# A change to a kernel

A Trainium2 kernel in Tile. Each change is traced through the code before it is run; then its result is given, and at the end why.

## The inputs

From the reference program:

~~~python
D_MODEL = 1024
BATCH = 1
SEQ = 512
DEPTH = 2
CHUNK = 64
QBLOCK = 128
HEAD_DIM = 64
HEADS_A = 8
HEADS_B = 8
WIDTH_A = HEADS_A * HEAD_DIM
WIDTH_B = HEADS_B * HEAD_DIM
D_MIX = WIDTH_A + WIDTH_B
IDX_HEADS = 8
IDX_DIM = 64
TOPK_MAX = 256
N_BUCKETS = 32
MAX_DISTANCE = 128
ALPHA = (2.0 * DEPTH) ** 0.25
DN_BETA = (8.0 * DEPTH) ** -0.25
LN_EPS = 1e-5
SPLIT_SIZES = (WIDTH_A, WIDTH_A, WIDTH_A, WIDTH_A,
               WIDTH_B, WIDTH_B, WIDTH_B, WIDTH_B,
               IDX_HEADS * IDX_DIM, IDX_DIM, IDX_HEADS)
N_IN = int(sum(SPLIT_SIZES))
SPLIT_POINTS = tuple(int(v) for v in np.cumsum(SPLIT_SIZES)[:-1])
V_COLS = ((2 * WIDTH_A, 3 * WIDTH_A), (4 * WIDTH_A + 2 * WIDTH_B, 4 * WIDTH_A + 3 * WIDTH_B))
kernel_name = "hybrid_stickbreak_dsa_deepnorm"
_drawn_inputs = setup_inputs
def setup_inputs(seed: int = 0) -> dict:
    key = jax.random.key(seed)
    k_x, k_in, k_out, k_g, k_b, k_rb = jax.random.split(key, 6)
    x = jax.random.normal(k_x, (BATCH, SEQ, D_MODEL), jnp.float32)
    col_scale = np.ones((N_IN,), np.float32)
    for lo, hi in V_COLS:
        col_scale[lo:hi] = DN_BETA
    w_in = (jax.random.normal(k_in, (DEPTH, D_MODEL, N_IN), jnp.float32)
            * (D_MODEL ** -0.5) * jnp.asarray(col_scale))
    w_out = jax.random.normal(k_out, (DEPTH, D_MIX, D_MODEL), jnp.float32) * (D_MIX ** -0.5) * DN_BETA
    ln_g = 1.0 + 0.02 * jax.random.normal(k_g, (DEPTH, D_MODEL), jnp.float32)
    ln_b = 0.02 * jax.random.normal(k_b, (DEPTH, D_MODEL), jnp.float32)
    rel_bias = 0.5 * jax.random.normal(k_rb, (N_BUCKETS, HEADS_B), jnp.float32)
    return {"x": x, "w_in": w_in, "w_out": w_out, "ln_g": ln_g, "ln_b": ln_b,
            "rel_bias": rel_bias}
def setup_inputs(seed=0):
    import zlib
    import numpy as np
    out = dict(_drawn_inputs(seed))
    spreads = {}
    factors = {'rel_bias': 6.778}
    for name, (base, spread) in spreads.items():
        noise = np.random.default_rng([zlib.crc32(name.encode()), seed]).standard_normal(out[name].shape)
        drawn = base * np.exp(spread * noise) if base else spread * noise
        out[name] = __import__('jax').numpy.asarray(drawn.astype(out[name].dtype))
    for name, factor in factors.items():
        out[name] = (out[name] * factor).astype(out[name].dtype)
    return out
~~~

## The kernel

This version passes the check below.

~~~python
import math
from contextlib import ExitStack
import numpy as np
import concourse.bass as bass
import concourse.tile as tile
from concourse import mybir
from concourse._compat import with_exitstack
from concourse.masks import make_identity
F32 = mybir.dt.float32
F32R = mybir.dt.float32r
BF16 = mybir.dt.bfloat16
AF = mybir.ActivationFunctionType
ALU = mybir.AluOpType
P = 128
D = 1024
S = 512
DEPTH = 2
KC = D // P
NTB = S // P
HD = 64
W256 = 256
TOPK = 128
N_BUCKETS = 32
MAX_DISTANCE = 128
ALPHA = (2.0 * DEPTH) ** 0.25
LN_EPS = 1e-5
SCALE = 1.0 / math.sqrt(HD)
NREL = 640
MASKED = -1.0e30
INADMISSIBLE = -1.0e38
TAKEN = -3.0e38
COL = {
    "A": {"q": 0, "k": 512, "v": 1024, "g": 1536},
    "B": {"q": 2048, "k": 2560, "v": 3072, "g": 3584},
}
GROUPS = [("A", 0), ("A", 1), ("B", 0), ("B", 1)]
UNITS = [("I", 0, "q"), ("I", 1, "q")]
UNITS += [("A", 0, c) for c in "kqvg"]
UNITS += [("A", 1, c) for c in "vkqg"]
UNITS += [("B", 0, c) for c in "vkqg"] + [("B", 1, "g")]
UNITS += [("B", 1, c) for c in "vkq"]
def unit_col(u):
    kind, i, c = u
    return (4096 if kind == "I" else COL[kind][c]) + i * W256
def t5_bucket(rel):
    half = N_BUCKETS // 2
    max_exact = half // 2
    ret = np.where(rel > 0, half, 0)
    n = np.abs(rel)
    edges = [8, 12, 16, 23, 32, 46, 64, 91]
    large = max_exact - 1 + sum((n >= e).astype(np.int64) for e in edges)
    return ret + np.where(n < max_exact, n, large)
@with_exitstack
def tile_hybrid(ctx: ExitStack, tc: tile.TileContext, xt, x, w_in, w_ki, w_out, ln_g, ln_b, rel_bias, onehot, out, depth=DEPTH):
    nc = tc.nc
    V, A, G, T = nc.vector, nc.scalar, nc.gpsimd, nc.tensor
    const = ctx.enter_context(tc.tile_pool(name="const", bufs=1))
    big = ctx.enter_context(tc.tile_pool(name="big", bufs=1))
    wp = ctx.enter_context(tc.tile_pool(name="wp", bufs=3))
    qp = ctx.enter_context(tc.tile_pool(name="qp", bufs=3))
    kp = ctx.enter_context(tc.tile_pool(name="kp", bufs=3))
    vp = ctx.enter_context(tc.tile_pool(name="vp", bufs=2))
    gp = ctx.enter_context(tc.tile_pool(name="gp", bufs=2))
    wk = ctx.enter_context(tc.tile_pool(name="wk", bufs=4))
    sm = ctx.enter_context(tc.tile_pool(name="sm", bufs=4))
    PS = bass.MemoryType.PSUM
    ppj = ctx.enter_context(tc.tile_pool(name="ppj", bufs=2, space=PS))
    pz = ctx.enter_context(tc.tile_pool(name="pz", bufs=2, space=PS))
    ptr = ctx.enter_context(tc.tile_pool(name="ptr", bufs=2, space=PS))
    po = ctx.enter_context(tc.tile_pool(name="po", bufs=2, space=PS))
    dp = ctx.enter_context(tc.tile_pool(name="dp", bufs=1, space=bass.MemoryType.DRAM))
    XH = big.tile([P, NTB, KC, P], F32R, name="XH")
    XL = big.tile([P, NTB, KC, P], F32R, name="XL")
    XN = big.tile([P, NTB, D], F32, name="XN")
    M = big.tile([P, 8, S], F32, name="M")
    AT = [[big.tile([P, 13 * P], F32R, name=f"AT{i}{j}") for j in range(2)] for i in range(2)]
    OM = [big.tile([P, S + 1], F32, name=f"OM{i}") for i in range(3)]
    mask = [const.tile([P, P * (b + 1)], BF16, name=f"mask{b}") for b in range(NTB)]
    scores = [None] + [big.tile([P, P * (b + 1)], F32, name=f"scores{b}") for b in range(1, NTB)]
    def at_block(t, sb, q0, nq):
        o = sb * 384 + q0 * P
        return t[:, o : o + nq * P]
    ident = const.tile([P, P], F32, name="ident")
    make_identity(nc, ident)
    identb = const.tile([P, P], BF16, name="identb")
    V.tensor_copy(identb, ident)
    tri = const.tile([P, P], BF16, name="tri")
    G.memset(tri, 0.0)
    G.affine_select(out=tri, in_=tri, compare_op=ALU.is_gt, fill=MASKED, base=0, pattern=[[-1, P]], channel_multiplier=1)
    V.memset(mask[0], 0.0)
    V.memset(mask[0][0:64, 64:P], MASKED)
    mhalf = const.tile([P, 1], F32, name="mhalf")
    V.memset(mhalf, -0.5)
    for t in OM:
        V.memset(t[:, S : S + 1], 1.0)
    for i in range(2):
        for j in range(2):
            V.memset(at_block(AT[i][j], 3, 2, 1).bitcast(F32), 0.0)
    def split(hi, lo, src, hi_engine=None, lo_engine=None):
        if hi_engine is V:
            V.tensor_copy(hi, src)
        else:
            A.activation(hi, src, AF.Copy)
        (lo_engine or V).tensor_tensor(lo, src, hi, ALU.subtract)
    class Stream:
        def __init__(self, specs):
            self.specs, self.done = specs, {}
        def prep(self, i):
            if i >= len(self.specs) or i in self.done:
                return
            src, n = self.specs[i]
            raw = wp.tile([P, 1024], F32, tag="raw", name=f"raw{i}")
            nc.sync.dma_start(raw[:, :n], src)
            hi = wp.tile([P, 1024], F32R, tag="whi", name=f"whi{i}")
            lo = wp.tile([P, 1024], F32R, tag="wlo", name=f"wlo{i}")
            split(hi[:, :n], lo[:, :n], raw[:, :n], lo_engine=G)
            self.done[i] = (hi, lo)
        def get(self, i):
            self.prep(i)
            self.prep(i + 1)
            return self.done[i]
    specs, index = [], {}
    for l in range(depth):
        for c in range(2):
            index[l, "ki", c] = len(specs)
            specs.append((w_ki[l, c], 4 * 72))
        for u, unit in enumerate(UNITS):
            for c in range(2):
                index[l, unit, c] = len(specs)
                specs.append((w_in[l, u, c], 1024))
        for part, mts in ((1, (0, 1, 2)), (2, (3,))):
            for half in range(2):
                for mt in mts:
                    index[l, "o", half, mt] = len(specs)
                    specs.append((w_out[l, half, mt], 1024))
    stream = Stream(specs)
    xraw = [wp.tile([P, 1024], F32, tag="raw", name=f"xraw{tb}") for tb in range(NTB)]
    for tb in range(NTB):
        nc.sync.dma_start(xraw[tb], xt[tb])
        split(XH[:, tb].rearrange("p a b -> p (a b)"), XL[:, tb].rearrange("p a b -> p (a b)"), xraw[tb])
    oh = kp.tile([P, 4, S], F32, tag="k", name="oh").rearrange("p a b -> p (a b)")
    f_sb = oh[:8, 1024 : 1024 + NREL]
    oh = oh[:N_BUCKETS, :NREL]
    nc.scalar.dma_start(oh, onehot)
    rb = const.tile([N_BUCKETS, 8], F32, name="rb")
    nc.scalar.dma_start(rb, rel_bias)
    f_dram = dp.tile([8, NREL], F32, name="f_dram")
    for c0, c1 in ((0, 512), (512, NREL)):
        pf = pz.tile([P, S], F32, tag="z", name="pf")
        T.matmul(pf[:8, : c1 - c0], rb, oh[:, c0:c1], start=True, stop=True)
        A.activation(f_sb[:, c0:c1], pf[:8, : c1 - c0], AF.Copy, scale=1.0 / SCALE)
    nc.scalar.dma_start(f_dram, f_sb)
    for tb in range(NTB):
        nc.scalar.dma_start(XN[:, tb], x[tb * P : (tb + 1) * P, :])
    def mm3(o, whi, wlo, kc, toks, first, last, swap=False):
        xh, xl = XH[:, toks, kc, :], XL[:, toks, kc, :]
        o = o.rearrange("p (a b) -> p a b", b=P)
        T.matmul(o, whi, xh, start=first, stop=False)
        T.matmul(o, whi, xl, start=False, stop=False)
        T.matmul(o, wlo, xh, start=False, stop=last)
    def project_t(l, key, ncols, evac, halves=1):
        chunks = [(c, min(c + P, ncols)) for c in range(0, ncols, P)]
        acc = [ppj.tile([P, S], F32, tag="pj", name=f"pj{c}") for c in range(len(chunks))]
        for h in range(2):
            whi, wlo = stream.get(index[l, *key, h])
            whi = whi[:, : 4 * ncols].rearrange("p (a b) -> p a b", a=4)
            wlo = wlo[:, : 4 * ncols].rearrange("p (a b) -> p a b", a=4)
            for c, (c0, c1) in enumerate(chunks):
                for k in range(4):
                    mm3(acc[c][: c1 - c0], whi[:, k, c0:c1], wlo[:, k, c0:c1], 4 * h + k, slice(0, NTB), h == 0 and k == 0, h == 1 and k == 3)
                if h == 1:
                    evac(c, acc[c])
    def twin(dst, src):
        nc.sync.dma_start(dst.bitcast(F32), src.bitcast(F32))
    def evac_q(tiles):
        def f(c, p):
            q = tiles[c]
            A.activation(q[0:64, 0, :], p[0:64], AF.Copy)
            A.activation(q[64:128, 1, :], p[64:128], AF.Copy)
            V.tensor_tensor(q[64:128, 0, :], p[0:64], q[0:64, 0, :], ALU.subtract)
            V.tensor_tensor(q[0:64, 1, :], p[64:128], q[64:128, 1, :], ALU.subtract)
        return f
    def evac_k(tiles):
        def f(c, p):
            k = tiles[c]
            A.activation(k[0:64, 0, :], p[0:64], AF.Copy)
            A.activation(k[64:128, 2, :], p[64:128], AF.Copy)
            V.tensor_tensor(k[0:64, 1, :], p[0:64], k[0:64, 0, :], ALU.subtract)
            V.tensor_tensor(k[64:128, 3, :], p[64:128], k[64:128, 2, :], ALU.subtract)
            twin(k[64:128, 0:2, :], k[0:64, 0:2, :])
            twin(k[0:64, 2:4, :], k[64:128, 2:4, :])
        return f
    def evac_g(pair0):
        def f(c, p):
            s = wk.tile([P, S], F32, tag="w", name="sig")
            A.activation(s, p, AF.Sigmoid)
            V.tensor_tensor(M[:, pair0 + c, :], p, s, ALU.mult)
        return f
    def project_v(l, unit, vt):
        hl = [stream.get(index[l, unit, h]) for h in range(2)]
        vv = vt.rearrange("p t (a r) -> p t a r", r=256)
        for tb in range(NTB):
            acc = ppj.tile([P, S], F32, tag="pj", name="pjv")[:, :W256]
            for kc in range(KC):
                whi, wlo = (t[:, (kc % 4) * W256 : (kc % 4 + 1) * W256] for t in hl[kc // 4])
                T.matmul(acc, XH[:, tb, kc, :], whi, start=kc == 0, stop=False)
                T.matmul(acc, XL[:, tb, kc, :], whi, start=False, stop=False)
                T.matmul(acc, XH[:, tb, kc, :], wlo, start=False, stop=kc == KC - 1)
            src = acc.rearrange("p (a r d) -> p a r d", r=2, d=HD)
            for r in range(2):
                hi = vv[:, tb, :, 192 * r : 192 * r + HD]
                lo = vv[:, tb, :, HD + HD * r : 2 * HD + HD * r]
                A.activation(hi, src[:, :, r, :], AF.Copy)
                V.tensor_tensor(lo, src[:, :, r, :], hi, ALU.subtract)
    def qk(q, slot, k, ks, qb, n):
        lhs = q[:, slot, qb * P : (qb + 1) * P]
        return [(lhs, k[:, ks, :n]), (lhs, k[:, ks + 1, :n])]
    def indexer_pair(pair, q, k, absw, sgn):
        for s in range(2):
            h = 2 * pair + s
            for qb in range(1, NTB):
                n = P * (qb + 1)
                z = pz.tile([P, S], F32, tag="z", name="zi")
                ops = qk(q, s, k, 0, qb, n)
                for i, (a, b) in enumerate(ops):
                    T.matmul(z[:, :n], a, b, start=i == 0, stop=i == 1)
                r = wk.tile([P, S], F32, tag="w", name="relu")
                A.activation(r[:, :n], z[:, :n], AF.Relu, scale=absw[:, qb, h : h + 1])
                if h == 0:
                    V.tensor_scalar(scores[qb], r[:, :n], sgn[:, qb, h : h + 1], None, ALU.mult)
                else:
                    V.scalar_tensor_tensor(scores[qb], r[:, :n], sgn[:, qb, h : h + 1], scores[qb], op0=ALU.mult, op1=ALU.add)
                if h == 7:
                    V.memset(scores[qb][0:64, n - 64 : n], INADMISSIBLE)
    def topk_round(qb):
        m8 = sm.tile([P, 8], F32, tag=f"m8{qb}", name="m8", bufs=2)
        V.max(m8, scores[qb])
        V.match_replace(scores[qb], m8, scores[qb], TAKEN)
    def make_mask(qb):
        V.tensor_scalar(mask[qb], scores[qb], -2.0e38, MASKED, ALU.is_gt, ALU.mult)
    at_turn = [0]
    om_turn = [0]
    def transposed(a, qb, at):
        n = P * (qb + 1)
        tr = ptr.tile([P, S], F32, tag="tr", name="tr")
        for sb in range(qb + 1):
            T.transpose(tr[:, sb * P : (sb + 1) * P], a[:, sb * P : (sb + 1) * P], ident)
        src = tr[:, :n].rearrange("p (s c) -> p s c", c=P)
        dst = []
        for t in at:
            base = t[:, qb * P : qb * P + P]
            dst.append(bass.AP(tensor=base.tensor, offset=base.offset, ap=[list(base.ap[0]), [384, qb + 1], [1, P]]))
        A.activation(dst[0], src, AF.Copy)
        V.tensor_tensor(dst[1], src, dst[0], ALU.subtract)
    def head_a(slot, q, k, ks, at):
        for qb in range(NTB):
            n = P * (qb + 1)
            nn = max(n, 256)
            z = pz.tile([P, S], F32, tag="z", name="za")
            (a, b), (c, d) = qk(q, slot, k, ks, qb, nn)
            T.matmul(z[:, :nn], a, b, start=True, stop=False)
            T.matmul(z[:, n - P : n], identb, tri, start=False, stop=False, skip_group_check=True)
            T.matmul(z[:, :nn], c, d, start=False, stop=True)
            om = OM[om_turn[0] % 3]
            om_turn[0] += 1
            be = wk.tile([P, S], F32, tag="w", name="be")
            A.activation(om[:, S - n : S], z[:, :n], AF.Sigmoid, scale=-SCALE)
            A.activation(be[:, :n], z[:, :n], AF.Sigmoid, scale=SCALE)
            rev = om[:, S - n : S][:, ::-1]
            V.tensor_tensor_scan(rev, rev, rev, 1.0, ALU.mult, ALU.min)
            V.tensor_tensor(be[:, :n], be[:, :n], om[:, S + 1 - n : S + 1], ALU.mult)
            transposed(be, qb, at)
    def head_b(h, slot, q, k, ks, at):
        g = gp.tile([P, S], F32, tag="g", name="gbias")
        base = f_dram[h : h + 1, 0:S]
        nc.sync.dma_start(g, bass.AP(tensor=base.tensor, offset=base.offset, ap=[[1, P], [1, S]]))
        mn = sm.tile([P, NTB], F32, tag="mn", name="mn")
        sums = sm.tile([P, NTB], F32, tag="sums", name="sums")
        rec = sm.tile([P, NTB], F32, tag="rec", name="rec")
        for qb in range(NTB):
            n = P * (qb + 1)
            nn = max(n, 256)
            z = pz.tile([P, S], F32, tag="z", name="zb")
            (a, b), (c, d) = qk(q, slot, k, ks, qb, nn)
            T.matmul(z[:, :nn], a, b, start=True, stop=False)
            T.matmul(z[:, :n], identb, mask[qb], start=False, stop=False, skip_group_check=True)
            T.matmul(z[:, :nn], c, d, start=False, stop=True)
            p = wk.tile([P, S], F32, tag="w", name="p")
            V.tensor_tensor_reduce(out=p[:, :n], in0=z[:, :n], in1=g[:, :n][:, ::-1], scale=-SCALE, scalar=3.0e38, op0=ALU.add, op1=ALU.min, accum_out=mn[:, qb : qb + 1])
            A.activation(p[:, :n], p[:, :n], AF.Exp, bias=mn[:, qb : qb + 1], scale=-1.0, accum_out=sums[:, qb : qb + 1])
            V.reciprocal(rec[:, qb : qb + 1], sums[:, qb : qb + 1])
            V.tensor_scalar(p[:, :n], p[:, :n], rec[:, qb : qb + 1], None, ALU.mult)
            transposed(p, qb, at)
    def av(o, vt, hh, at):
        first = True
        for sb, q0 in ((0, 0), (1, 1), (2, 2), (3, 2)):
            for j in range(2):
                nq = NTB - q0
                T.matmul(o[:, q0 * P :], vt[:, sb, hh * P : (hh + 1) * P], at_block(at[j], sb, q0, nq), start=first, stop=sb == 3 and j == 1)
                first = False
    def mix(pair, s, o):
        hi, lo = (slice(0, 64), slice(64, 128)) if s == 0 else (slice(64, 128), slice(0, 64))
        t = wk.tile([P, S], F32, tag="w", name="mixt")
        A.activation(t[hi], o[lo], AF.Copy)
        V.tensor_tensor(t[hi], o[hi], t[hi], ALU.add)
        G.tensor_tensor(M[hi, pair, :], M[hi, pair, :], t[hi], ALU.mult)
    def attention(kind, pair, s, q, k, vt, vh):
        at = AT[at_turn[0] % 2]
        at_turn[0] += 1
        if kind == "A":
            head_a(s, q, k, 2 * s, at)
        else:
            head_b(2 * (pair - 4) + s, s, q, k, 2 * s, at)
        o = po.tile([P, S], F32, tag="o", name="o")
        av(o, vt, vh, at)
        mix(pair, s, o)
    for l in range(depth):
        last_layer = l == depth - 1
        ki = kp.tile([P, 4, S], F32R, tag="k", name="ki")
        wt = wk.tile([P, S], F32, tag="w", name="wt")
        absw = sm.tile([P, NTB, 8], F32, tag="absw", name="absw", bufs=1)
        sgn = sm.tile([P, NTB, 8], F32, tag="sgn", name="sgn", bufs=1)
        def evac_ki(c, p):
            A.activation(ki[0:64, 0, :], p[0:64], AF.Copy)
            V.tensor_tensor(ki[0:64, 1, :], p[0:64], ki[0:64, 0, :], ALU.subtract)
            twin(ki[64:128, 0:2, :], ki[0:64, 0:2, :])
            V.tensor_copy(wt[64:72], p[64:72])
            tw = ptr.tile([P, S], F32, tag="tr", name="tw")
            for tb in range(NTB):
                T.transpose(tw[:, tb * 8 : (tb + 1) * 8], wt[64:72, tb * P : (tb + 1) * P], ident[64:72, 64:72])
            tv = tw[:, : NTB * 8].rearrange("p (a b) -> p a b", b=8)
            V.tensor_scalar(sgn, tv, 0.0, 2.0, ALU.is_ge, ALU.mult)
            V.tensor_scalar(sgn, sgn, -1.0, None, ALU.add)
            V.tensor_tensor(absw, tv, sgn, ALU.mult)
        project_t(l, ("ki",), 72, evac_ki)
        for u in range(2):
            qi = [qp.tile([P, 2, S], F32R, tag="q", name=f"qi{u}{c}") for c in range(2)]
            project_t(l, (("I", u, "q"),), W256, evac_q(qi))
            for c in range(2):
                indexer_pair(2 * u + c, qi[c], ki, absw, sgn)
        rounds = [qb for _ in range(TOPK // 8) for qb in range(1, NTB)]
        def topk_slice(n):
            for _ in range(n):
                if rounds:
                    topk_round(rounds.pop(0))
            if not rounds and not made[0]:
                made[0] = True
                for qb in range(1, NTB):
                    make_mask(qb)
        made = [False]
        QKV = {}
        def project(kind, i, c):
            g = (kind, i)
            if c == "v":
                QKV[g, "v"] = vp.tile([P, NTB, 4 * P], F32R, tag="v", name="vt")
                project_v(l, (kind, i, c), QKV[g, "v"])
            elif c == "g":
                project_t(l, ((kind, i, c),), W256, evac_g(2 * GROUPS.index(g)))
            else:
                pool = qp if c == "q" else kp
                tiles = [pool.tile([P, 2 if c == "q" else 4, S], F32R, tag=c, name=f"{c}t{j}") for j in range(2)]
                QKV[g, c] = tiles
                project_t(l, ((kind, i, c),), W256, (evac_q if c == "q" else evac_k)(tiles))
        todo = list(UNITS[2:])
        for _ in range(4):
            project(*todo.pop(0))
        ahead = {0: [1, 1, 1, 1], 1: [1, 1, 1, 2], 2: [1, 1, 1, 0], 3: [0, 0, 0, 0]}
        for gi, (kind, i) in enumerate(GROUPS):
            for hh in range(4):
                pair = 2 * gi + hh // 2
                attention(kind, pair, hh % 2, QKV[(kind, i), "q"][hh // 2], QKV[(kind, i), "k"][hh // 2], QKV[(kind, i), "v"], hh)
                if kind == "A":
                    topk_slice(6)
                for _ in range(ahead[gi][hh]):
                    project(*todo.pop(0))
        gb = kp.tile([P, 2, D], F32, tag="k", name="gb")
        for j, t in enumerate((ln_g, ln_b)):
            row = t[l : l + 1, :]
            nc.sync.dma_start(gb[:, j, :], bass.AP(tensor=row.tensor, offset=row.offset, ap=[[0, P], [1, D]]))
        def mix_split(pair):
            hi, lo = XH[:, :, pair, :], XL[:, :, pair, :]
            src = M[:, pair, :].rearrange("p (a b) -> p a b", b=P)
            A.activation(hi, src, AF.Copy)
            V.tensor_tensor(lo, src, hi, ALU.subtract)
        def out_project(half, mts, tb, w):
            acc = ppj.tile([P, S], F32, tag="pj", name="pjo")
            n = 0
            for mt in mts:
                for j in range(2):
                    m = 2 * mt + j
                    whi, wlo = (t[:, j * S : (j + 1) * S] for t in w[mt])
                    T.matmul(acc, XH[:, tb, m, :], whi, start=n == 0, stop=False)
                    T.matmul(acc, XL[:, tb, m, :], whi, start=False, stop=False)
                    n += 1
                    T.matmul(acc, XH[:, tb, m, :], wlo, start=False, stop=n == 2 * len(mts))
            return acc
        for pair in range(6):
            mix_split(pair)
        for half in range(2):
            w = {mt: stream.get(index[l, "o", half, mt]) for mt in range(3)}
            for tb in range(NTB):
                acc = out_project(half, range(3), tb, w)
                r = XN[:, tb, half * S : (half + 1) * S]
                V.scalar_tensor_tensor(r, r, ALPHA, acc, op0=ALU.mult, op1=ALU.add)
        for pair in (6, 7):
            mix_split(pair)
        w = [{3: stream.get(index[l, "o", half, 3])} for half in range(2)]
        for tb in range(NTB):
            stats = sm.tile([P, 2, 6], F32, tag="stats", name="stats")
            for half in range(2):
                acc = out_project(half, (3,), tb, w[half])
                r = XN[:, tb, half * S : (half + 1) * S]
                V.tensor_tensor(r, acc, r, ALU.add)
                V.bn_stats(stats[:, half, :], r)
            mv = sm.tile([P, 2], F32, tag="mv", name="mv")
            V.bn_aggr(mv, stats.rearrange("p a b -> p (a b)"))
            rs = sm.tile([P, 2], F32, tag="rs", name="rs")
            V.tensor_scalar(rs[:, 1:2], mv[:, 1:2], LN_EPS, None, ALU.add)
            G.tensor_tensor(rs[:, 0:1], rs[:, 1:2], mhalf, ALU.pow)
            nb = sm.tile([P, 1], F32, tag="nb", name="nb")
            V.scalar_tensor_tensor(nb, mv[:, 0:1], -1.0, rs[:, 0:1], op0=ALU.mult, op1=ALU.mult)
            xn = XN[:, tb, :]
            A.activation(xn, xn, AF.Identity, bias=nb, scale=rs[:, 0:1])
            V.tensor_tensor(xn, xn, gb[:, 0, :], ALU.mult)
            G.tensor_tensor(xn, xn, gb[:, 1, :], ALU.add)
            if last_layer:
                nc.sync.dma_start(out[tb * P : (tb + 1) * P, :], xn)
            else:
                for c in range(2):
                    tr = ptr.tile([P, S], F32, tag="tr", name="trx")
                    for k in range(4):
                        T.transpose(tr[:, k * P : (k + 1) * P], XN[:, tb, (4 * c + k) * P : (4 * c + k + 1) * P], ident)
                    hi = XH[:, tb, 4 * c : 4 * c + 4, :].rearrange("p a b -> p (a b)")
                    lo = XL[:, tb, 4 * c : 4 * c + 4, :].rearrange("p a b -> p (a b)")
                    A.activation(hi, tr, AF.Copy)
                    V.tensor_tensor(lo, tr, hi, ALU.subtract)
def pack(inputs):
    x = np.asarray(inputs["x"])[0]
    w_in, w_out = np.asarray(inputs["w_in"]), np.asarray(inputs["w_out"])
    n = w_in.shape[0]
    w = w_in.reshape(n, 2, 4, P, -1).transpose(0, 1, 3, 2, 4)
    units = np.stack([w[..., unit_col(u) : unit_col(u) + W256] for u in UNITS], axis=1)
    wo = w_out.reshape(n, 4, 2, P, 2, S).transpose(0, 4, 1, 3, 2, 5)
    rel = P - 1 - np.arange(NREL)
    onehot = (t5_bucket(rel)[None, :] == np.arange(N_BUCKETS)[:, None]).astype(np.float32)
    return {
        "xt": np.ascontiguousarray(x.reshape(NTB, P, KC, P).transpose(0, 3, 2, 1)).reshape(NTB, P, KC * P),
        "x": np.ascontiguousarray(x),
        "w_in": np.ascontiguousarray(units).reshape(n, len(UNITS), 2, P, 1024),
        "w_ki": np.ascontiguousarray(w[..., 4608:4680]).reshape(n, 2, P, 4 * 72),
        "w_out": np.ascontiguousarray(wo).reshape(n, 2, 4, P, 1024),
        "ln_g": np.ascontiguousarray(inputs["ln_g"]),
        "ln_b": np.ascontiguousarray(inputs["ln_b"]),
        "rel_bias": np.ascontiguousarray(inputs["rel_bias"]),
        "onehot": onehot,
    }
def kernel(**inputs):
    import concourse.bacc as _bacc
    import concourse.tile as _tile
    from concourse.bass_utils import run_bass_kernel_spmd as _run
    nc = _bacc.Bacc("TRN2", target_bir_lowering=False, num_devices=1)
    packed = pack(inputs)
    arrays, args = {}, []
    for name, a in packed.items():
        arrays[f"in_{name}_dram"] = a
        args.append(nc.dram_tensor(f"in_{name}_dram", a.shape, mybir.dt.from_np(a.dtype), kind="ExternalInput").ap())
    args.append(nc.dram_tensor("out_0_dram", (S, D), F32, kind="ExternalOutput").ap())
    with _tile.TileContext(nc) as tc:
        tile_hybrid(tc, *args)
    r = _run(nc, [arrays], core_ids=[0])
    return r.results[0]["out_0_dram"].reshape(1, S, D)
~~~

## The check

Each version is built for the chip and then run in the instruction-level simulator with its race detector on. The run must end, and the outputs must be finite and agree with the reference within bounds. A version can fail by a data race, a semaphore race, a deadlock, NaN or inf, wrong values, a read of memory that it has not written, or a refusal by the build. The simulator fills memory that was never written with NaN and refuses most reads of bytes that still belong to an earlier tile. Tile gives a tile its slot at its first write; tiles of one tag take their slots in the order in which the code first writes them, while other ready work may be reordered; a deadlock over slots is found when the kernel is built.

## Change 1, to the kernel above

~~~diff
--- before.py
+++ after.py
@@ -56,7 +56,7 @@
     V, A, G, T = nc.vector, nc.scalar, nc.gpsimd, nc.tensor
     const = ctx.enter_context(tc.tile_pool(name="const", bufs=1))
     big = ctx.enter_context(tc.tile_pool(name="big", bufs=1))
-    wp = ctx.enter_context(tc.tile_pool(name="wp", bufs=3))
+    wp = ctx.enter_context(tc.tile_pool(name="wp", bufs=4))
     qp = ctx.enter_context(tc.tile_pool(name="qp", bufs=3))
     kp = ctx.enter_context(tc.tile_pool(name="kp", bufs=3))
     vp = ctx.enter_context(tc.tile_pool(name="vp", bufs=2))
@@ -76,7 +76,7 @@
     AT = [[big.tile([P, 13 * P], F32R, name=f"AT{i}{j}") for j in range(2)] for i in range(2)]
     OM = [big.tile([P, S + 1], F32, name=f"OM{i}") for i in range(3)]
     mask = [const.tile([P, P * (b + 1)], BF16, name=f"mask{b}") for b in range(NTB)]
-    scores = [None] + [big.tile([P, P * (b + 1)], F32, name=f"scores{b}") for b in range(1, NTB)]
+    scores = [None] + [M[:, 3 + b, : P * (b + 1)] for b in range(1, NTB)]
     def at_block(t, sb, q0, nq):
         o = sb * 384 + q0 * P
         return t[:, o : o + nq * P]
@@ -89,8 +89,6 @@
     G.affine_select(out=tri, in_=tri, compare_op=ALU.is_gt, fill=MASKED, base=0, pattern=[[-1, P]], channel_multiplier=1)
     V.memset(mask[0], 0.0)
     V.memset(mask[0][0:64, 64:P], MASKED)
-    mhalf = const.tile([P, 1], F32, name="mhalf")
-    V.memset(mhalf, -0.5)
     for t in OM:
         V.memset(t[:, S : S + 1], 1.0)
     for i in range(2):
@@ -105,53 +103,58 @@
     class Stream:
         def __init__(self, specs):
             self.specs, self.done = specs, {}
-        def prep(self, i):
+        def prep(self, i, pieces=1):
             if i >= len(self.specs) or i in self.done:
                 return
             src, n = self.specs[i]
-            raw = wp.tile([P, 1024], F32, tag="raw", name=f"raw{i}")
-            nc.sync.dma_start(raw[:, :n], src)
+            raw = wp.tile([P, 1024], F32, tag="raw", name=f"raw{i}", bufs=2)
             hi = wp.tile([P, 1024], F32R, tag="whi", name=f"whi{i}")
             lo = wp.tile([P, 1024], F32R, tag="wlo", name=f"wlo{i}")
-            split(hi[:, :n], lo[:, :n], raw[:, :n], lo_engine=G)
+            for j in range(pieces):
+                c = slice(j * n // pieces, (j + 1) * n // pieces)
+                nc.sync.dma_start(raw[:, c], src[:, c])
+                split(hi[:, c], lo[:, c], raw[:, c], lo_engine=G)
             self.done[i] = (hi, lo)
         def get(self, i):
             self.prep(i)
             self.prep(i + 1)
             return self.done[i]
     specs, index = [], {}
+    def units(l):
+        return UNITS if l == 0 else [("A", 0, "v")] + [u for u in UNITS if u != ("A", 0, "v")]
     for l in range(depth):
-        for c in range(2):
-            index[l, "ki", c] = len(specs)
-            specs.append((w_ki[l, c], 4 * 72))
-        for u, unit in enumerate(UNITS):
+        for u, unit in enumerate(units(l)):
+            if unit == ("I", 0, "q"):
+                for c in range(2):
+                    index[l, "ki", c] = len(specs)
+                    specs.append((w_ki[l, c], 4 * 72))
             for c in range(2):
                 index[l, unit, c] = len(specs)
-                specs.append((w_in[l, u, c], 1024))
-        for part, mts in ((1, (0, 1, 2)), (2, (3,))):
-            for half in range(2):
-                for mt in mts:
-                    index[l, "o", half, mt] = len(specs)
-                    specs.append((w_out[l, half, mt], 1024))
+                specs.append((w_in[l, UNITS.index(unit), c], 1024))
+        for half in range(2):
+            for mt in range(4):
+                index[l, "o", half, mt] = len(specs)
+                specs.append((w_out[l, half, mt], 1024))
     stream = Stream(specs)
-    xraw = [wp.tile([P, 1024], F32, tag="raw", name=f"xraw{tb}") for tb in range(NTB)]
-    for tb in range(NTB):
-        nc.sync.dma_start(xraw[tb], xt[tb])
-        split(XH[:, tb].rearrange("p a b -> p (a b)"), XL[:, tb].rearrange("p a b -> p (a b)"), xraw[tb])
-    oh = kp.tile([P, 4, S], F32, tag="k", name="oh").rearrange("p a b -> p (a b)")
-    f_sb = oh[:8, 1024 : 1024 + NREL]
-    oh = oh[:N_BUCKETS, :NREL]
-    nc.scalar.dma_start(oh, onehot)
-    rb = const.tile([N_BUCKETS, 8], F32, name="rb")
-    nc.scalar.dma_start(rb, rel_bias)
+    def load_x(kc, n):
+        raw = XN.rearrange("p a b -> p (a b)")[:, kc * S : (kc + n) * S]
+        nc.sync.dma_start(raw, xt[:, kc * S : (kc + n) * S])
+        for k in range(kc, kc + n):
+            src = raw[:, (k - kc) * S : (k - kc + 1) * S].rearrange("p (a b) -> p a b", b=P)
+            split(XH[:, :, k, :], XL[:, :, k, :], src)
+    def load_bias_table():
+        oh = kp.tile([P, 4, S], F32, tag="k", name="oh").rearrange("p a b -> p (a b)")
+        f_sb = oh[:8, 1024 : 1024 + NREL]
+        oh = oh[:N_BUCKETS, :NREL]
+        nc.sync.dma_start(oh, onehot)
+        rb = const.tile([N_BUCKETS, 8], F32, name="rb")
+        nc.sync.dma_start(rb, rel_bias)
+        for c0, c1 in ((0, 512), (512, NREL)):
+            pf = pz.tile([P, S], F32, tag="z", name="pf")
+            T.matmul(pf[:8, : c1 - c0], rb, oh[:, c0:c1], start=True, stop=True)
+            A.activation(f_sb[:, c0:c1], pf[:8, : c1 - c0], AF.Copy, scale=1.0 / SCALE)
+        nc.sync.dma_start(f_dram, f_sb)
     f_dram = dp.tile([8, NREL], F32, name="f_dram")
-    for c0, c1 in ((0, 512), (512, NREL)):
-        pf = pz.tile([P, S], F32, tag="z", name="pf")
-        T.matmul(pf[:8, : c1 - c0], rb, oh[:, c0:c1], start=True, stop=True)
-        A.activation(f_sb[:, c0:c1], pf[:8, : c1 - c0], AF.Copy, scale=1.0 / SCALE)
-    nc.scalar.dma_start(f_dram, f_sb)
-    for tb in range(NTB):
-        nc.scalar.dma_start(XN[:, tb], x[tb * P : (tb + 1) * P, :])
     def mm3(o, whi, wlo, kc, toks, first, last, swap=False):
         xh, xl = XH[:, toks, kc, :], XL[:, toks, kc, :]
         o = o.rearrange("p (a b) -> p a b", b=P)
@@ -332,22 +335,6 @@
             V.tensor_scalar(sgn, tv, 0.0, 2.0, ALU.is_ge, ALU.mult)
             V.tensor_scalar(sgn, sgn, -1.0, None, ALU.add)
             V.tensor_tensor(absw, tv, sgn, ALU.mult)
-        project_t(l, ("ki",), 72, evac_ki)
-        for u in range(2):
-            qi = [qp.tile([P, 2, S], F32R, tag="q", name=f"qi{u}{c}") for c in range(2)]
-            project_t(l, (("I", u, "q"),), W256, evac_q(qi))
-            for c in range(2):
-                indexer_pair(2 * u + c, qi[c], ki, absw, sgn)
-        rounds = [qb for _ in range(TOPK // 8) for qb in range(1, NTB)]
-        def topk_slice(n):
-            for _ in range(n):
-                if rounds:
-                    topk_round(rounds.pop(0))
-            if not rounds and not made[0]:
-                made[0] = True
-                for qb in range(1, NTB):
-                    make_mask(qb)
-        made = [False]
         QKV = {}
         def project(kind, i, c):
             g = (kind, i)
@@ -361,8 +348,57 @@
                 tiles = [pool.tile([P, 2 if c == "q" else 4, S], F32R, tag=c, name=f"{c}t{j}") for j in range(2)]
                 QKV[g, c] = tiles
                 project_t(l, ((kind, i, c),), W256, (evac_q if c == "q" else evac_k)(tiles))
-        todo = list(UNITS[2:])
-        for _ in range(4):
+        todo = list(units(l))
+        qi = [qp.tile([P, 2, S], F32R, tag="q", name=f"qi0{c}") for c in range(2)]
+        if l == 0:
+            todo.pop(0)
+            k0, u0 = index[l, "ki", 0], index[l, ("I", 0, "q"), 0]
+            accs = [ppj.tile([P, S], F32, tag="pj", name=f"pjs{c}") for c in range(2)]
+            accs.append(po.tile([P, S], F32, tag="o", name="pjs2"))
+            load_x(0, 1)
+            stream.prep(k0)
+            stream.prep(u0, pieces=2)
+            load_x(1, 1)
+            load_x(2, 2)
+            stream.prep(k0 + 1)
+            stream.prep(u0 + 1, pieces=2)
+            load_x(4, 2)
+            load_x(6, 2)
+            for k in range(KC):
+                h, kk = divmod(k, 4)
+                for c, acc in enumerate(accs):
+                    t, n, o = (k0, 72, 0) if c == 0 else (u0, W256, (c - 1) * P)
+                    whi, wlo = (w[:, kk * n + o : kk * n + min(o + P, n)] for w in stream.done[t + h])
+                    mm3(acc[: min(P, n)], whi, wlo, k, slice(0, NTB), k == 0, k == KC - 1)
+            evac_ki(0, accs[0])
+            for c in range(2):
+                evac_q(qi)(c, accs[c + 1])
+        else:
+            project(*todo.pop(0))
+            todo.pop(0)
+            project_t(l, ("ki",), 72, evac_ki)
+            project_t(l, (("I", 0, "q"),), W256, evac_q(qi))
+        for u in range(2):
+            if u:
+                qi = [qp.tile([P, 2, S], F32R, tag="q", name=f"qi{u}{c}") for c in range(2)]
+                project_t(l, (todo.pop(0),), W256, evac_q(qi))
+            for c in range(2):
+                indexer_pair(2 * u + c, qi[c], ki, absw, sgn)
+        if l == 0:
+            for tb in range(NTB):
+                nc.sync.dma_start(XN[:, tb], x[tb * P : (tb + 1) * P, :])
+            load_bias_table()
+        rounds = [qb for _ in range(TOPK // 8) for qb in range(1, NTB)]
+        def topk_slice(n):
+            for _ in range(n):
+                if rounds:
+                    topk_round(rounds.pop(0))
+            if not rounds and not made[0]:
+                made[0] = True
+                for qb in range(1, NTB):
+                    make_mask(qb)
+        made = [False]
+        for _ in range(4 if l == 0 else 3):
             project(*todo.pop(0))
         ahead = {0: [1, 1, 1, 1], 1: [1, 1, 1, 2], 2: [1, 1, 1, 0], 3: [0, 0, 0, 0]}
         for gi, (kind, i) in enumerate(GROUPS):
@@ -382,7 +418,7 @@
             src = M[:, pair, :].rearrange("p (a b) -> p a b", b=P)
             A.activation(hi, src, AF.Copy)
             V.tensor_tensor(lo, src, hi, ALU.subtract)
-        def out_project(half, mts, tb, w):
+        def out_project(mts, tb, w):
             acc = ppj.tile([P, S], F32, tag="pj", name="pjo")
             n = 0
             for mt in mts:
@@ -394,35 +430,40 @@
                     n += 1
                     T.matmul(acc, XH[:, tb, m, :], wlo, start=False, stop=n == 2 * len(mts))
             return acc
+        def residual(tb, half):
+            return XN[:, tb, half * S : (half + 1) * S]
         for pair in range(6):
             mix_split(pair)
-        for half in range(2):
-            w = {mt: stream.get(index[l, "o", half, mt]) for mt in range(3)}
-            for tb in range(NTB):
-                acc = out_project(half, range(3), tb, w)
-                r = XN[:, tb, half * S : (half + 1) * S]
-                V.scalar_tensor_tensor(r, r, ALPHA, acc, op0=ALU.mult, op1=ALU.add)
+        w = {mt: stream.get(index[l, "o", 0, mt]) for mt in range(3)}
+        for tb in range(NTB):
+            acc = out_project(range(3), tb, w)
+            r = residual(tb, 0)
+            V.scalar_tensor_tensor(r, r, ALPHA, acc, op0=ALU.mult, op1=ALU.add)
         for pair in (6, 7):
             mix_split(pair)
-        w = [{3: stream.get(index[l, "o", half, 3])} for half in range(2)]
+        w = {3: stream.get(index[l, "o", 0, 3])}
+        stats = sm.tile([P, NTB, 2, 6], F32, tag="stats", name="stats", bufs=1)
         for tb in range(NTB):
-            stats = sm.tile([P, 2, 6], F32, tag="stats", name="stats")
+            acc = out_project((3,), tb, w)
+            r = residual(tb, 0)
+            V.tensor_tensor(r, acc, r, ALU.add)
+            V.bn_stats(stats[:, tb, 0, :], r)
+        w = {mt: stream.get(index[l, "o", 1, mt]) for mt in range(4)}
+        for tb in range(NTB):
+            acc = out_project(range(4), tb, w)
+            r = residual(tb, 1)
+            V.scalar_tensor_tensor(r, r, ALPHA, acc, op0=ALU.mult, op1=ALU.add)
+            V.bn_stats(stats[:, tb, 1, :], r)
+            mv = sm.tile([P, 2], F32, tag="mv", name="mv")
+            V.bn_aggr(mv, stats[:, tb].rearrange("p a b -> p (a b)"))
+            rs = sm.tile([P, 1], F32, tag="rs", name="rs")
+            G.tensor_scalar(rs, mv[:, 1:2], LN_EPS, -0.5, ALU.add, ALU.pow)
             for half in range(2):
-                acc = out_project(half, (3,), tb, w[half])
-                r = XN[:, tb, half * S : (half + 1) * S]
-                V.tensor_tensor(r, acc, r, ALU.add)
-                V.bn_stats(stats[:, half, :], r)
-            mv = sm.tile([P, 2], F32, tag="mv", name="mv")
-            V.bn_aggr(mv, stats.rearrange("p a b -> p (a b)"))
-            rs = sm.tile([P, 2], F32, tag="rs", name="rs")
-            V.tensor_scalar(rs[:, 1:2], mv[:, 1:2], LN_EPS, None, ALU.add)
-            G.tensor_tensor(rs[:, 0:1], rs[:, 1:2], mhalf, ALU.pow)
-            nb = sm.tile([P, 1], F32, tag="nb", name="nb")
-            V.scalar_tensor_tensor(nb, mv[:, 0:1], -1.0, rs[:, 0:1], op0=ALU.mult, op1=ALU.mult)
+                r = residual(tb, half)
+                c = slice(half * S, (half + 1) * S)
+                V.scalar_tensor_tensor(r, r, mv[:, 0:1], gb[:, 0, c], op0=ALU.subtract, op1=ALU.mult)
+                V.scalar_tensor_tensor(r, r, rs, gb[:, 1, c], op0=ALU.mult, op1=ALU.add)
             xn = XN[:, tb, :]
-            A.activation(xn, xn, AF.Identity, bias=nb, scale=rs[:, 0:1])
-            V.tensor_tensor(xn, xn, gb[:, 0, :], ALU.mult)
-            G.tensor_tensor(xn, xn, gb[:, 1, :], ALU.add)
             if last_layer:
                 nc.sync.dma_start(out[tb * P : (tb + 1) * P, :], xn)
             else:
@@ -444,7 +485,7 @@
     rel = P - 1 - np.arange(NREL)
     onehot = (t5_bucket(rel)[None, :] == np.arange(N_BUCKETS)[:, None]).astype(np.float32)
     return {
-        "xt": np.ascontiguousarray(x.reshape(NTB, P, KC, P).transpose(0, 3, 2, 1)).reshape(NTB, P, KC * P),
+        "xt": np.ascontiguousarray(x.reshape(S, KC, P).transpose(2, 1, 0)).reshape(P, KC * S),
         "x": np.ascontiguousarray(x),
         "w_in": np.ascontiguousarray(units).reshape(n, len(UNITS), 2, P, 1024),
         "w_ki": np.ascontiguousarray(w[..., 4608:4680]).reshape(n, 2, P, 4 * 72),
~~~

### Trace

1. The hunks in order:
 - `wp` goes to `bufs=4`.
 - `scores[b]` becomes `M[:, 3 + b, ...]`, so M rows 4, 5 and 6.
 - `mhalf` is removed.
 - `prep` gains `pieces`, and tag `raw` gets `bufs=2`.
 - The spec order changes: layer 1 begins with ("A", 0, "v"), and `w_out` is half-major.
 - `load_x` stages x inside XN. The bias table moves into a function issued on `nc.sync`.
 - Layer 0 opens with three interleaved accumulators, two `pj` and one `o`.
 - The loads of XN and of the bias table move after the indexer.
 - Output projection splits half 0 as 3+1 and runs half 1 whole. `stats` holds all four token blocks. The layer norm is rewritten.
 - `xt` is repacked to (P, KC*S).

2. Does a gate overwrite `scores` before the masks are made? `evac_g` writes `M[:, pair0 + c, :]`: rows 0,1 for A0; 2,3 for A1; 4,5 for B0; 6,7 for B1. There are 16·3 = 48 rounds. `topk_slice(6)` runs after each of eight A heads, so the 48th round and all `make_mask` calls are emitted at gi=1, hh=3. The order of `todo` is A0 (4), A1 (4), B0 v,k,q,g, then B1 g,v,k,q. `ahead[1] = [1, 1, 1, 2]` takes B0 v, k, q at hh 0 to 2, and takes B0 g and B1 g at hh=3, after the `topk_slice` line. The dependency tracker therefore sees mask reads of M first and gate writes later. Layer 1's indexer writes rows 4 to 6 after layer 0's `mix_split(6)`. Each score row is first written by the `h == 0` `tensor_scalar` over all n columns. Closed by the position of `topk_slice(6)` before the project loop.

3. `todo` counts. In layer 0, one pop removes I0, u=1 pops I1, and four projects take A0 k,q,v,g; twelve remain, and `ahead` sums to 4+5+3 = 12. In layer 1 the first pop projects A0 v, then I0 and I1 are popped, and three projects take k, q, g; again twelve remain. `specs` uses `UNITS.index(unit)`, which matches the order of `pack`.

4. Opening matmuls. Here k0 = 0 and u0 = 2; specs 0, 2, 1, 3 are prepared, filling exactly four `whi` and four `wlo` slots. At k=0: h=0, c=0 takes columns 0:72 of spec 0; c=1 takes 0:128 and c=2 takes 128:256 of spec 2. At k=5: h=1, kk=1, giving 72:144 of spec 1 and 256:384 and 384:512 of spec 3. At k=7 the slices end at 288 and 1024, the full widths. With `pieces=2`, columns 0:512 and 512:1024 are both written. Each accumulator is its own bank, so the interleaved `start` flags cannot clear each other's bits, as the Trainium skill's PSUM page states the zero region. `evac_ki` reads 72 rows, all of them written.

5. x staging. `xt` is now [P, KC, S] flattened. `load_x(6, 2)` writes XN flat 3072:4096, the last of 4·1024 columns; the calls cover k = 0, 1, 2–3, 4–5, 6–7. `XH[:, :, k, :]` is [P,4,128] against 512 tokens viewed as (a b), so token a·128+b lands in block a. The later `nc.sync.dma_start(XN[:, tb], ...)` overwrites staging that the splits read; those are tracked accesses of one tile, so the DMA waits for the readers. The first residual read comes at the output projection, after these loads.

6. Bias table. `oh` takes tag `k` after `ki`; next come the two A0 k tiles, over three slots. The third slot is free for the first, and the second needs `ki`, whose last readers are indexer matmuls already emitted. `f_dram` is created before `load_bias_table()` is called and is written before any `head_b` read in the code. Read and write may now share the sync queue, which the skill's DMA page says gives no ordering; the order comes from the tracked DRAM tile's semaphore. The furthest element read from a row is 127+511 = 638, under 640.

7. Do the output weights deadlock? Half 0 first prepares o(0,0..3): four tiles, four slots. `get` of o(0,3) then prepares o(1,0), whose slot frees after the 3-part matmuls already emitted. The four-element `w` prepares o(1,1..3), and the last `get` also prepares the next layer's first weight, a fifth tile. Its write needs the slot of o(1,0), released after the tb=3 matmuls that come later in the code. Do those matmuls depend on the fifth tile? They read specs o(1,0..3), XH and XL, and need a `pj` slot freed by Vector. The waiting ACT and Pool split feeds none of them, and the scheduler may place other ready work first. No cycle. Layer 1's last `get` stops at `i >= len(self.specs)`.

8. Accumulation in `out_project`: for four mts, n runs 0 to 8; `start` holds only on the first matmul and `stop` at n == 8. Half 0 gives ALPHA·r + parts 0–2, then + part 3; half 1 gives ALPHA·r + all parts. XH blocks 6 and 7 are split before either use. Layer 0's transposes rewrite `XH[:, tb]` after half 1's matmuls for that tb.

9. Layer norm. `stats[:, tb, 0, :]` is written in the half 0 loop and `[:, tb, 1, :]` just before `bn_aggr`, which sees 12 contiguous values. `G.tensor_scalar(rs, ..., LN_EPS, -0.5, ALU.add, ALU.pow)` gives (var+eps)^-0.5 from SBUF to SBUF, so Pool touches no PSUM. Then (r − mean)·g, and ·rs + b, equals the previous formula. `acc` is the only PSUM input of its instruction. Whether Pool's scalar form accepts `pow` the Trainium skill does not say; the tensor form with `pow` ran before on Pool.

10. Space: `raw` 2, `whi` 4 and `wlo` 4 tiles of 4096 B make 40960 B against 36864, so +4096. Scores drop (256+384+512)·4 = 4608 B. Before padding, `stats` stays 192 B, from four of 48, and the rs tiles shrink. The total falls slightly. PSUM remains 8 banks, with `pjs2` using an existing `o` slot.

11. Weighing: the riskiest new access is the score rows inside M, closed by both late gates following `make_mask` at gi=1, hh=3; the fifth weight tile closes because no reader of o(1,0) waits on it. No fault was traced. The remaining doubt is the acceptance of Pool's `pow` immediate. The forecast is a pass.

Verdict before the run: it passes the check (chance of passing: 88 in 100).

### Result

The version was refused by the build.

~~~text
AssertionError: tensor_scalar on nc.gpsimd: op0=add and op1=pow must each be one of bypass, add, subtract, mult, max, min, is_equal, is_gt, is_ge, is_le, is_lt, the Pool engine's TENSOR_SCALAR op set (neuron-cc: NCC_IXCG966 "Instruction engine check failed (Pool)"; a bit-vector op pair is a Vector-engine-only form there, NCC_IBIR766). not_equal and the bit-vector ops run on nc.vector.tensor_scalar; divide, pow, mod and abs_max on neither engine's tensor_scalar
  line 510, in kernel: tile_hybrid(tc, *args)
  line 460, in tile_hybrid: G.tensor_scalar(rs, mv[:, 1:2], LN_EPS, -0.5, ALU.add, ALU.pow)
~~~

## Trying a fix

The message, uncut, refuses line 460, `G.tensor_scalar(rs, mv[:, 1:2], LN_EPS, -0.5, ALU.add, ALU.pow)`: op0 `add` is in Pool's printed TENSOR_SCALAR set, op1 `pow` is not. Line 510 is only the call of `tile_hybrid`. The change set this off by fusing Vector's add of `LN_EPS` and Pool's `tensor_tensor` `pow` into one scalar-form instruction, and by deleting `mhalf`. Step 9 left the form open without settling it. Moving the line to Vector is no cure, since the message excludes `pow` from both engines' `tensor_scalar`. A repair must supply (var + eps)^-0.5 in `rs`. The tensor form with `mhalf` built in the passing kernel, so it returns, with the add made in place in `mv[:, 1:2]`; column 0 keeps the mean. No other printed `tensor_scalar` uses `pow` or runs on Pool.

~~~diff
--- before.py
+++ after.py
@@ -90,4 +90,6 @@
     V.memset(mask[0], 0.0)
     V.memset(mask[0][0:64, 64:P], MASKED)
+    mhalf = const.tile([P, 1], F32, name="mhalf")
+    V.memset(mhalf, -0.5)
     for t in OM:
         V.memset(t[:, S : S + 1], 1.0)
@@ -458,5 +460,6 @@
             V.bn_aggr(mv, stats[:, tb].rearrange("p a b -> p (a b)"))
             rs = sm.tile([P, 1], F32, tag="rs", name="rs")
-            G.tensor_scalar(rs, mv[:, 1:2], LN_EPS, -0.5, ALU.add, ALU.pow)
+            V.tensor_scalar(mv[:, 1:2], mv[:, 1:2], LN_EPS, None, ALU.add)
+            G.tensor_tensor(rs, mv[:, 1:2], mhalf, ALU.pow)
             for half in range(2):
                 r = residual(tb, half)
~~~

Both restored forms passed before, and `rs` stays [P, 1] for its two readers. The in-place add follows `bn_aggr` on Vector, and Pool's read of `mv` is tracked. `mhalf` adds one four-byte column before padding, well below the space the score tiles freed. The refusal came during layer 0, so layer 1 and slot scheduling are still unbuilt; the fifth weight tile is the main remaining risk, but its wait feeds no reader of the tile it replaces. Chance of passing: 90 in 100.

The patched version passed the check.

The run confirms that the two-instruction form builds and gives values within the bounds, though it was not run on a chip. The patch cures the fault. It gives up the fused add and power and the removal of `mhalf`, and `mv[:, 1:2]` no longer holds the plain variance, which no later line reads. The pass covers the rest of change 1 together with the patch, so no other hunk is proven alone.

## Why change 1 failed

An op is legal or illegal for one instruction on one engine. The build's message supplies this rule, with the op set of Pool's scalar form.

Before the change, the lines were protected by their split: Vector's scalar form did only the add, and the power went through Pool's tensor form, with its exponent read from a `[P, 1]` tile. Making the exponent an immediate moved the power into an instruction that lacks it.

On a chip. The build refuses this version, so no program exists and nothing reaches a chip.

The trace in hindsight. Step 9 went wrong. It settled that the line reads and writes SBUF and computes (var+eps)^-0.5, and then left its legality open beside the remark "the tensor form with `pow` ran before on Pool". That success says nothing about `tensor_scalar`, which is another instruction with its own op set. Step 11 named the doubt and still forecast a pass at 88.

The printed code gave a hint: the earlier kernel kept a `[P, 1]` tile `mhalf` only to supply the exponent as a tensor, and did the `LN_EPS` add separately on Vector. That does not prove the scalar form illegal, but it should have weighed more. Certainty needed Pool's op list for `tensor_scalar`, which the message prints.

Step 7 holds: the patched version keeps that weight order and builds without a deadlock.

To carry over. When a change moves an op into another instruction or to another engine, as by fusing an elementwise pair into one `tensor_scalar` on `nc.gpsimd`, check each op against that instruction's own op set on that engine. An op accepted by `tensor_tensor` there, such as `pow` with a constant tile, is not thereby accepted by `tensor_scalar`.
